# A change to a kernel

A Trainium2 kernel in Tile for eight cores. Each change is traced through the code before it is run; then its result is given, and at the end why.

## The inputs

From the reference program:

~~~python
D_MODEL = 1024
BATCH = 1
SEQ = 512
DEPTH = 2
N_MIXERS = 2
N_A = (DEPTH + 1) // 2
N_B = DEPTH // 2
D_RNN = D_MODEL
LRU_BLOCKS = 16
LRU_BW = D_RNN // LRU_BLOCKS
LRU_CONV = 4
LRU_C = 8.0
RWKV_N = 64
RWKV_H = D_MODEL // RWKV_N
R_DECAY = 64
R_AAA = 64
R_GATE = 160
GN_EPS = 64e-5
D_FF = 3 * D_MODEL
FFN_CONV = 3
RMS_EPS = 1e-6
kernel_name = 'hybrid_rglru_rwkv7_convffn'
~~~

The reference program's inputs, by name, type and shape, before any split over the cores:

~~~text
x: bfloat16 [1, 512, 1024]
lru_norm: bfloat16 [1, 1024]
lru_w_in: bfloat16 [1, 1024, 2048]
lru_b_in: bfloat16 [1, 2048]
lru_conv_w: bfloat16 [1, 4, 1024]
lru_conv_b: bfloat16 [1, 1024]
lru_gate_w: bfloat16 [1, 2, 16, 64, 64]
lru_gate_b: bfloat16 [1, 2, 16, 64]
lru_lambda: bfloat16 [1, 1024]
lru_w_out: bfloat16 [1, 1024, 1024]
lru_b_out: bfloat16 [1, 1024]
rwkv_norm: bfloat16 [1, 1024]
rwkv_mix: bfloat16 [1, 6, 1024]
rwkv_w_rkv: bfloat16 [1, 3, 1024, 1024]
rwkv_w0: bfloat16 [1, 1024]
rwkv_w1: bfloat16 [1, 1024, 64]
rwkv_w2: bfloat16 [1, 64, 1024]
rwkv_a0: bfloat16 [1, 1024]
rwkv_a1: bfloat16 [1, 1024, 64]
rwkv_a2: bfloat16 [1, 64, 1024]
rwkv_g1: bfloat16 [1, 1024, 160]
rwkv_g2: bfloat16 [1, 160, 1024]
rwkv_k_k: bfloat16 [1, 1024]
rwkv_k_a: bfloat16 [1, 1024]
rwkv_r_k: bfloat16 [1, 16, 64]
rwkv_ln_w: bfloat16 [1, 1024]
rwkv_ln_b: bfloat16 [1, 1024]
rwkv_w_out: bfloat16 [1, 1024, 1024]
ffn_norm: bfloat16 [2, 1024]
ffn_w_up: bfloat16 [2, 1024, 6144]
ffn_conv_w: bfloat16 [2, 3, 3072]
ffn_conv_b: bfloat16 [2, 3072]
ffn_w_down: bfloat16 [2, 3072, 1024]
final_norm: bfloat16 [1024]
~~~

## The kernel

This version passes the check below. Parts that the changes do not touch are left out, as marked.

~~~python
import concourse.bass as bass
from concourse import mybir
ACT = mybir.ActivationFunctionType
OP = mybir.AluOpType
BF = mybir.dt.bfloat16
F32 = mybir.dt.float32
I32 = mybir.dt.int32
CORES = ("core_a", "core_b", "hbm")
GROUPS = [list(range(8))]
AXX = mybir.AxisListType.X
T = 128
NCH = 4
SEQ = 512
KAPPA = 0.5 * 0.6065306597126334
RMS_EPS = 1e-6
GN_EPS = 64e-5
class Ev:
    def __init__(self):
        self.t = None
class Weaver:
    def __init__(self, psum=8):
        self.free = {}
        self.streams = []
        self.psum = psum
    def add(self, gen, prio, t=0.0):
        self.streams.append([gen, prio, t, None])
    def run(self):
        for st in self.streams:
            st[3] = next(st[0], None)
        while self.streams:
            best, bk = None, None
            progressed = False
            for st in list(self.streams):
                req = st[3]
                while req is not None:
                    k = req[0]
                    if k == "set":
                        req[1].t = st[2] + req[2]
                    elif k == "wait":
                        if req[1].t is None:
                            break
                        st[2] = max(st[2], req[1].t)
                    elif k == "acq":
                        if self.psum < req[1]:
                            break
                        self.psum -= req[1]
                    elif k == "rel":
                        self.psum += req[1]
                    elif k == "spawn":
                        self.streams.append([req[1], st[1], st[2], next(req[1], None)])
                    else:
                        break
                    progressed = True
                    req = next(st[0], None)
                st[3] = req
                if req is None:
                    self.streams.remove(st)
                    progressed = True
                    continue
                if req[0] in ("wait", "acq"):
                    continue
                start = max(self.free.get(req[0], 0.0), st[2])
                key = (start, st[1])
                if bk is None or key < bk:
                    best, bk = st, key
            if progressed:
                continue
            assert best is not None, "weave: no runnable stream"
            req = best[3]
            end = bk[0] + req[1]
            self.free[req[0]] = end
            best[2] = end + 150.0
            best[3] = next(best[0], None)
def v(*ns):
    return ("V", sum(65 + n / 0.96 for n in ns))
def a(*ns):
    return ("A", sum(170 + n / 1.2 for n in ns))
def p(cols):
    return ("P", cols * 0.5)
def g(*ns):
    return ("G", sum(120 + 2.0 * n for n in ns))
STAGGER = 2000.0
SEND = ("G", 60)
def input_shard_spec():
    last = lambda n: tuple([None] * (n - 1) + [CORES])
    return {
# ... lines 87 to 94 left out
        "rwkv_w_out": last(3), "ffn_norm": last(2), "ffn_conv_w": last(3),
        "ffn_conv_b": last(2), "ffn_w_down": last(3), "final_norm": last(1),
    }
def kernel(tc, ins, outs):
    nc = tc.nc
    ins = {k: v[tuple(slice(None) for _ in v.shape)] for k, v in ins.items()}
    V, A, PE, GP, SY = nc.vector, nc.scalar, nc.tensor, nc.gpsimd, nc.sync
    out = outs[0]
    pid = SY.partition_id()
    from contextlib import ExitStack
    es = ExitStack()
    with es:
        wv = Weaver()
# ... lines 108 to 113 left out
        def PS(shape, dt=F32):
            return pp.tile(shape, dt, name="ps", tag="ps")
        def ct(shape, dt, name):
            return cp.tile(shape, dt, name=name)
        def wt(shape, dt, name, bufs=2):
            return cur[0].tile(shape, dt, name=name, tag=name, bufs=bufs)
        def lt(shape, dt, name):
            return lp.tile(shape, dt, name=name, bufs=1)
        x = ins["x"]
        xt = [lt([128, 1024], BF, f"xt{c}") for c in range(NCH)]
        SY.dma_start(out=xt[0][:], in_=x[0, 0:T, :])
        A.dma_start(out=xt[1][:], in_=x[0, T:2 * T, :])
        rows = {}
        vraw = [lt([64, 128], BF, "vraw0"), lt([64, 128], BF, "vraw1")]
        nrow = [0, 0]
        def vrow(name, ap, n, eng, k):
            r0 = nrow[k]
            eng.dma_start(out=vraw[k][r0:r0 + n, :], in_=ap)
            rows[name] = 64 * k + r0
            nrow[k] += n
        def flat(name, p_=128):
            return ins[name].flatten().rearrange("(r p) -> r p", p=p_)
        vrow("lnorm", flat("lru_norm"), 8, GP, 0)
        vrow("lam", flat("lru_lambda"), 1, GP, 0)
        vrow("cw", flat("lru_conv_w"), 4, GP, 0)
        vrow("cb", flat("lru_conv_b"), 1, GP, 0)
        vrow("gb", flat("lru_gate_b"), 2, GP, 0)
        vrow("b_out", flat("lru_b_out"), 1, GP, 0)
        w_in = lt([128, 8, 256], BF, "w_in")
        wi = ins["lru_w_in"][0].rearrange("(r p) c -> p r c", p=128)
        SY.dma_start(out=w_in[:, :, 128:256], in_=wi[:, :, bass.ds(pid * 128 + 1024, 128)])
        SY.dma_start(out=w_in[:, :, 0:128], in_=wi[:, :, bass.ds(pid * 128, 128)])
        vrow("b_y", flat("lru_b_in")[bass.ds(pid, 1), :], 1, SY, 0)
        vrow("b_x", flat("lru_b_in")[bass.ds(pid + 8, 1), :], 1, SY, 0)
        gwbd = ct([128, 2, 128], BF, "gwbd")
        V.memset(gwbd[:], 0.0)
        for n in range(2):
            A.dma_start(out=gwbd[64 * n:64 * n + 64, :, 64 * n:64 * n + 64],
                        in_=ins["lru_gate_w"][0, :, n].rearrange("g c d -> c g d"))
        for c in range(2, NCH):
            A.dma_start(out=xt[c][:], in_=x[0, c * T:(c + 1) * T, :])
        xo = lt([128, NCH, 128], BF, "xo")
        SY.dma_start(out=xo[:], in_=x[0, :, bass.ds(pid * 128, 128)].rearrange("(c p) d -> p c d", p=128))
        vrow("fcw", flat("ffn_conv_w"), 18, GP, 1)
        vrow("fnorm", flat("ffn_norm"), 2, GP, 1)
        vrow("rnorm", flat("rwkv_norm"), 1, GP, 1)
        vrow("mix", flat("rwkv_mix"), 6, GP, 1)
        vrow("w0", flat("rwkv_w0"), 1, GP, 1)
        vrow("a0", flat("rwkv_a0"), 1, GP, 1)
        vrow("k_k", flat("rwkv_k_k"), 1, GP, 1)
        vrow("k_a", flat("rwkv_k_a"), 1, GP, 1)
        vrow("r_k", flat("rwkv_r_k"), 1, GP, 1)
        vrow("ln_w", flat("rwkv_ln_w"), 1, GP, 1)
        vrow("ln_b", flat("rwkv_ln_b"), 1, GP, 1)
        vrow("fin", flat("final_norm"), 1, GP, 1)
        w_lo = ct([128, 8, 128], BF, "w_lo")
        SY.dma_start(out=w_lo[:], in_=ins["lru_w_out"][0].rearrange("(r p) c -> p r c", p=128))
        fcb = ct([1, 6 * 128], BF, "fcb")
        A.dma_start(out=fcb[:], in_=ins["ffn_conv_b"].flatten().rearrange("(o p) -> o p", o=1))
        w_up, w_dn = [], []
        def load_ffn(l):
            u = ct([128, 8, 768], BF, f"w_up{l}")
            src = ins["ffn_w_up"][l].rearrange("(r p) c -> p r c", p=128)
            SY.dma_start(out=u[:, :, 0:384], in_=src[:, :, bass.ds(pid * 384, 384)])
            SY.dma_start(out=u[:, :, 384:768], in_=src[:, :, bass.ds(pid * 384 + 3072, 384)])
            d = ct([128, 24, 128], BF, f"w_dn{l}")
            SY.dma_start(out=d[:], in_=ins["ffn_w_down"][l].rearrange("(r p) c -> p r c", p=128))
            w_up.append(u)
            w_dn.append(d)
        load_ffn(0)
        l1w = ct([128, 8, 288], BF, "l1w")
        SY.dma_start(out=l1w[:, :, 0:64], in_=ins["rwkv_w1"][0].rearrange("(r p) c -> p r c", p=128))
        SY.dma_start(out=l1w[:, :, 64:128], in_=ins["rwkv_a1"][0].rearrange("(r p) c -> p r c", p=128))
        SY.dma_start(out=l1w[:, :, 128:288], in_=ins["rwkv_g1"][0].rearrange("(r p) c -> p r c", p=128))
        w_rkv = ct([128, 3, 8, 128], BF, "w_rkv")
        for s in range(3):
            SY.dma_start(out=w_rkv[:, s], in_=ins["rwkv_w_rkv"][0, s].rearrange("(r p) c -> p r c", p=128))
        l2w = ct([128, 4, 128], BF, "l2w")
        V.memset(l2w[:], 0.0)
        SY.dma_start(out=l2w[0:64, 0, :], in_=ins["rwkv_w2"][0])
        SY.dma_start(out=l2w[64:128, 1, :], in_=ins["rwkv_a2"][0])
        SY.dma_start(out=l2w[:, 2, :], in_=ins["rwkv_g2"][0, 0:128])
        SY.dma_start(out=l2w[0:32, 3, :], in_=ins["rwkv_g2"][0, 128:160])
        w_ro = ct([128, 8, 128], BF, "w_ro")
        SY.dma_start(out=w_ro[:], in_=ins["rwkv_w_out"][0].rearrange("(r p) c -> p r c", p=128))
        load_ffn(1)
        idf = ct([128, 128], F32, "idf")
        GP.memset(idf[:], 0.0)
        GP.affine_select(out=idf[:], in_=idf[:], compare_op=OP.not_equal, fill=1.0, base=0,
                         pattern=[[-1, 128]], channel_multiplier=1)
        idb = ct([128, 128], BF, "idb")
        V.tensor_copy(idb[:], idf[:])
        onesf = ct([128, 128], F32, "onesf")
        V.memset(onesf[:], 1.0)
        onesb = ct([128, 128], BF, "onesb")
        V.memset(onesb[:], 1.0)
        vec = ct([128, 128], F32, "vec")
        def vec_load(k):
            n = nrow[k]
            pv = PS([128, 64], BF)
            PE.transpose(pv[:, 0:n], vraw[k][0:n, :], idb[0:n, 0:n])
            V.tensor_copy(vec[:, 64 * k:64 * k + n], pv[:, 0:n])
        def vc(name, i=0):
            j = rows[name] + i
            return vec[:, j:j + 1]
        vec_load(0)
        dv = ct([128, 16], F32, "dv")
        A.activation(dv[:, 2:3], vc("lam"), ACT.Abs)
        A.activation(dv[:, 3:4], dv[:, 2:3], ACT.Exp, scale=-1.0)
        A.activation(dv[:, 4:5], dv[:, 3:4], ACT.Ln, bias=1.0)
        V.tensor_scalar(dv[:, 0:2], vec[:, rows["gb"]:rows["gb"] + 2], 0.5, None, op0=OP.mult)
        V.tensor_scalar(dv[:, 5:6], vc("lam"), -1.0, 0.0, op0=OP.mult, op1=OP.max)
        V.tensor_tensor(dv[:, 6:7], dv[:, 4:5], dv[:, 5:6], OP.add)
        V.tensor_scalar(dv[:, 7:8], dv[:, 6:7], 4.0, None, op0=OP.mult)
        sp4 = dv[:, 7:8]
        dl = ct([128, 4, 128], BF, "dl")
        w_ing = lt([128, 8, 256], BF, "w_ing")
        def rsq_seed(x_, n):
            h = sp.tile([128, 4], F32, name="rq_h")
            y = sp.tile([128, 4], F32, name="rq_y")
            t = sp.tile([128, 4], F32, name="rq_t")
            ii = sp.tile([128, 4], I32, name="rq_i")
            return h, y, t, ii
        def rsqrt(x_, n):
            h, y, t, ii = rsq_seed(x_, n)
            yield v(1, 1)
            V.tensor_scalar(ii[:, 0:n], x_.bitcast(I32), 1, None, op0=OP.logical_shift_right)
            V.tensor_scalar(h[:, 0:n], x_, -0.5, None, op0=OP.mult)
            yield v(1)
            V.tensor_scalar(y[:, 0:n].bitcast(I32), ii[:, 0:n], -1, 0x5f3759df, op0=OP.mult, op1=OP.add)
            for it in range(3 if n == 1 else 2):
                if n == 1:
                    yield v(1)
                    V.tensor_scalar(t[:, 0:1], y[:, 0:1], y[:, 0:1], h[:, 0:1], op0=OP.mult, op1=OP.mult)
                    yield v(1)
                    V.tensor_scalar(y[:, 0:1], t[:, 0:1], 1.5, y[:, 0:1], op0=OP.add, op1=OP.mult)
                    if it == 1:
                        break
                else:
                    yield v(1)
                    V.tensor_tensor(t[:, 0:n], y[:, 0:n], y[:, 0:n], OP.mult)
                    yield v(1)
                    V.tensor_tensor(t[:, 0:n], t[:, 0:n], h[:, 0:n], OP.mult)
                    yield v(1)
                    V.scalar_tensor_tensor(y[:, 0:n], t[:, 0:n], 1.5, y[:, 0:n], op0=OP.add, op1=OP.mult)
            return y
# ... lines 260 to 263 left out
        fhid = [big, big]
        mixg = big
        lin = [ct([128, 8, 48], BF, f"lin{c}") for c in range(NCH)]
        lall = [ct([128, 8, 48], BF, f"lall{c}") for c in range(NCH)]
        rhid = [ct([128, 8, T], BF, f"rhid{c}") for c in range(NCH)]
        fin = hF[0]
        allbufs = (hidL + [b for s in stat for b in s] + [b for s in hF for b in s]
                   + big + lin + lall + rhid)
        cc = es.enter_context(tc.collective(replica_groups=GROUPS, shared_outs=[b[:] for b in allbufs],
                                            sems=len(allbufs) + 3 * NCH))
        semi = [0]
        def xchg(dst, src, **kw):
            s = cc.sems[semi[0]]
            semi[0] += 1
            inc = cc.remote_dma_broadcast_einops(dst, src, remote_sem=s, **kw)
            cc.wait_inc(s, inc, acquire=[dst])
        def allgather(dst, src):
            xchg(dst, src, repeat="R p f -> S p R f")
        X = ct([128, NCH, T], F32, "X")
        h0 = lt([128, 8, SEQ], BF, "h0")
        U = ct([128, 3 + SEQ], BF, "U")
        V.memset(U[:, 0:3], 0.0)
        HS = ct([128, SEQ], F32, "HS")
        evh0 = [Ev() for _ in range(NCH)]
        evU = [Ev() for _ in range(2)]
        evHS = [Ev() for _ in range(2)]
        evL = [Ev() for _ in range(2)]
        evX = Ev()
        evW = Ev()
        TL = 256
        def g_x0(c):
            ss = wt([128, 1], F32, "ss0", 4)
            if c % 2 == 0:
                junk = wt([128, 1024], BF, "junk", 1)
                yield a(1024)
                A.activation(junk[:], xt[c][:], ACT.Square, accum_out=ss[:])
            else:
                junk = wt([128, 1024], BF, "junk2", 1)
                yield v(1024)
                V.tensor_tensor_reduce(junk[:], xt[c][:], xt[c][:], 1.0, 0.0, op0=OP.mult, op1=OP.add, accum_out=ss[:])
            ms = wt([128, 1], F32, "ms0", 4)
            yield v(1)
            V.tensor_scalar(ms[:], ss[:], 1.0 / 1024, RMS_EPS, op0=OP.mult, op1=OP.add)
            y = yield from rsqrt(ms[:], 1)
            xs = wt([128, 1024], BF, "xs0")
            yield v(256)
            V.tensor_scalar(xs[:], xt[c][:], y[:, 0:1], None, op0=OP.mult)
            yield ("acq", 1)
            pt = PS([128, 8, T], BF)
            yield p(1024)
            for r in range(8):
                PE.transpose(pt[:, r, :], xs[:, r * 128:(r + 1) * 128], idb[:])
            yield v(512)
            V.tensor_copy(h0[:, 4:8, c * T:(c + 1) * T], pt[:, 4:8, :])
            A.copy(h0[:, 0:4, c * T:(c + 1) * T], pt[:, 0:4, :])
            yield ("rel", 1)
            yield ("set", evh0[c], 200)
        def g_w():
            yield ("V", 500)
            for j in range(4):
                V.tensor_scalar(dl[:, j, :], idb[:], vc("cw", j), None, op0=OP.mult)
            yield ("V", 1600)
            for r in range(8):
                V.tensor_scalar(w_ing[:, r, :], w_in[:, r, :], vc("lnorm", r), None, op0=OP.mult)
            yield ("set", evW, 100)
            yield ("acq", 1)
            px = PS([128, NCH, T], BF)
            yield p(512)
            for c in range(NCH):
                PE.transpose(px[:, c, :], xo[:, c, :], idb[:])
            yield a(512)
            A.copy(X[:], px[:])
            yield ("rel", 1)
            yield ("set", evX, 100)
        def g_lru(c):
            t0 = c * TL
            for k in (2 * c, 2 * c + 1):
                yield ("wait", evh0[k])
            yield ("wait", evW)
            yield ("acq", 2)
            pu = PS([128, 2, TL])
            for j in (1, 0):
                yield p(8 * TL)
                for r in range(8):
                    PE.matmul(pu[:, j, :], lhsT=w_ing[:, r, j * 128:(j + 1) * 128], rhs=h0[:, r, t0:t0 + TL],
                              start=r == 0, stop=r == 7)
            yield v(TL)
            V.tensor_scalar(U[:, 3 + t0:3 + t0 + TL], pu[:, 1, :], vc("b_x"), None, op0=OP.add)
            yield ("set", evU[c], 0)
            if c > 0:
                yield ("wait", evU[c - 1])
# ... lines 355 to 403 left out
            V.tensor_tensor_scan(HS[:, t0:t0 + TL], sr[:, 1, :], b2[:],
                                 0.0 if c == 0 else HS[:, t0 - 1:t0], op0=OP.mult, op1=OP.add)
            yield ("set", evHS[c], 0)
            ho = wt([128, TL], BF, "ho")
            yield v(TL)
            V.tensor_tensor(ho[:], HS[:, t0:t0 + TL], yb[:], OP.mult)
            yield SEND
            allgather(hidL[c][:], ho[:])
            yield ("set", evL[c], 2700)
        w1 = Weaver()
        for c in range(NCH):
            w1.add(g_x0(c), c)
        w1.add(g_w(), 5)
        for c in range(2):
            w1.add(g_lru(c), 10 + c)
        w1.run()
        vec_load(1)
        df = ct([128, 18, 128], BF, "df")
        for j in range(18):
            GP.tensor_scalar(df[:, j, :], idb[:], vc("fcw", j), None, op0=OP.mult)
        ti = wt([128, 64], I32, "ti", 1)
        si = wt([128, 64], I32, "si", 1)
        GP.iota(ti[:], pattern=[[1, 64]], base=0, channel_multiplier=0)
        GP.iota(si[:], pattern=[[0, 64]], base=0, channel_multiplier=1)
        V.tensor_scalar(si[:], si[:], 63, None, op0=OP.bitwise_and)
        tf_ = wt([128, 64], F32, "tf_", 1)
        sf_ = wt([128, 64], F32, "sf_", 1)
        V.tensor_copy(tf_[:], ti[:])
        V.tensor_copy(sf_[:], si[:])
        mQK = ct([128, 4, 64], BF, "mQK")
        for j in range(4):
            V.tensor_tensor(mQK[:, j, :], tf_[:], sf_[:], OP.is_gt if j % 2 == 0 else OP.is_ge)
        I64 = ct([128, 64], BF, "I64")
        V.tensor_tensor(I64[:], tf_[:], sf_[:], OP.is_equal)
        xi = wt([128, 64], I32, "xi", 1)
        V.tensor_tensor(xi[:], ti[:], si[:], OP.bitwise_xor)
        mlv = ct([128, 6, 64], BF, "mlv")
        for l in range(6):
            xs_ = wt([128, 64], I32, "xs_")
            V.tensor_scalar(xs_[:], xi[:], l, None, op0=OP.logical_shift_right)
            xf_ = wt([128, 64], F32, "xf_")
            V.tensor_copy(xf_[:], xs_[:])
            V.tensor_scalar(mlv[:, l, :], xf_[:], 1.0, None, op0=OP.is_equal)
        mA = ct([128, 2, 64], BF, "mA")
        lowm = wt([128, 64], BF, "lowm", 1)
        V.tensor_tensor(lowm[:], tf_[:], sf_[:], OP.is_lt)
        V.tensor_tensor(mA[:, 0, :], mlv[:, 0, :], lowm[:], OP.mult)
        V.tensor_tensor(mA[:, 1, :], mlv[:, 0, :], mQK[:, 0, :], OP.mult)
        bo = ct([128, 128], BF, "bo")
        V.memset(bo[:], 0.0)
        V.memset(bo[0:64, 0:64], 1.0)
        V.memset(bo[64:128, 64:128], 1.0)
        boc = ct([128, 2], BF, "boc")
        V.memset(boc[:], 0.0)
        V.memset(boc[0:64, 0:1], 1.0)
        V.memset(boc[64:128, 1:2], 1.0)
        V.tensor_scalar(dv[:, 8:9], vc("w0"), 0.5, None, op0=OP.mult)
        V.tensor_scalar(dv[:, 9:10], vc("a0"), 0.5, None, op0=OP.mult)
        V.tensor_scalar(dv[:, 10:11], vc("k_a"), 0.5, None, op0=OP.mult)
        V.tensor_scalar(dv[:, 11:12], vc("k_a"), -0.5, 1.0, op0=OP.mult, op1=OP.add)
        pg = PS([128, 1])
        PE.matmul(pg[:], lhsT=l2w[:, 2, :], rhs=onesb[:, 0:1], start=True, stop=False)
        PE.matmul(pg[:], lhsT=l2w[:, 3, :], rhs=onesb[:, 0:1], start=False, stop=True)
        V.tensor_scalar(dv[:, 12:13], pg[:], 0.5, None, op0=OP.mult)
        lru_es.close()
        cur[0] = es.enter_context(tc.sbuf_pool(name="work", bufs=2, reuse_waits="tile"))
        def norm_send(n, c, ev):
            s = wt([128, T], BF, "nsq", 4)
            yield a(T)
            A.activation(s[:], X[:, c, :], ACT.Square)
            yield ("acq", 1)
            pn = PS([128, 1])
            yield p(16)
            PE.matmul(pn[:], lhsT=s[:], rhs=onesb[:, 0:1], start=True, stop=True)
            sv = wt([128, 1], F32, "nsv", 4)
            yield v(1)
            V.tensor_scalar(sv[:], pn[:], 128 * RMS_EPS, None, op0=OP.add)
            yield ("rel", 1)
            yield SEND
            xchg(stat[n][c][:].rearrange("p (r o) -> p r o", o=1), sv[:], repeat="R p o -> S p R o")
            yield ("set", ev, 1300)
        def norm_rstd(n, c):
            m = wt([128, 1], F32, "nm", 4)
            yield v(8)
            V.tensor_reduce(m[:], stat[n][c][:], axis=AXX, op=OP.add)
            y = yield from rsqrt(m[:], 1)
            return y
        def norm_bc(n, c):
            y = yield from norm_rstd(n, c)
            dg = wt([128, T], F32, "dg", 2)
            yield v(T / 2)
            V.tensor_scalar(dg[:], idf[:], y[:, 0:1], 32.0, op0=OP.mult, op1=OP.mult)
            yield ("acq", 1)
            pb_ = PS([128, T])
            yield p(4 * T)
            PE.matmul(pb_[:], lhsT=onesf[:], rhs=dg[:], start=True, stop=True)
            return pb_
        Gt = [ct([128, 3, 2 + SEQ], BF, f"Gt{l}") for l in range(2)]
        for l in range(2):
            GP.memset(Gt[l][:, :, 0:2], 0.0)
        evG = [[Ev() for _ in range(NCH)] for l in range(2)]
        def ffn(l, c, n, evs):
            yield ("wait", evs)
            pb_ = yield from norm_bc(n, c)
            h_ = wt([128, T], BF, "fh", 4)
            yield v(T)
            V.scalar_tensor_tensor(h_[:], X[:, c, :], vc("fnorm", l), pb_[:], op0=OP.mult, op1=OP.mult)
            yield ("rel", 1)
            yield SEND
            allgather(hF[l][c][:], h_[:])
            e1 = Ev()
            yield ("set", e1, 2000)
            yield ("wait", e1)
            h = hF[l][c]
            yield ("acq", 3)
            pgate = PS([128, 3, T])
            pup = PS([128, 3, T])
            for f in range(3):
                yield p(8 * T)
                for r in range(8):
                    PE.matmul(pgate[:, f, :], lhsT=w_up[l][:, r, f * 128:(f + 1) * 128], rhs=h[:, r, :],
                              start=r == 0, stop=r == 7)
            yield a(384)
            A.copy(Gt[l][:, :, 2 + c * T:2 + (c + 1) * T], pgate[:])
            yield ("set", evG[l][c], 0)
            for f in range(3):
                yield p(8 * T)
                for r in range(8):
                    PE.matmul(pup[:, f, :], lhsT=w_up[l][:, r, 384 + f * 128:384 + (f + 1) * 128], rhs=h[:, r, :],
                              start=r == 0, stop=r == 7)
            if c > 0:
# ... lines 535 to 537 left out
            for f in range(3):
                PE.matmul(pcv[:, f, :], lhsT=fcb[:, (l * 3 + f) * 128:(l * 3 + f + 1) * 128], rhs=onesb[0:1, 0:T],
                          start=True, stop=False)
                for k in range(3):
                    PE.matmul(pcv[:, f, :], lhsT=df[:, l * 9 + k * 3 + f, :], rhs=Gt[l][:, f, c * T + k:c * T + k + T],
                              start=False, stop=k == 2)
            ge = wt([128, 3, T], BF, "ge")
            yield a(384)
# ... lines 546 to 548 left out
            V.tensor_tensor(fo[:], pup[:], ge[:], OP.mult)
            yield ("rel", 3)
            yield SEND
            allgather(fhid[l][c][:].rearrange("p r f t -> p r (f t)"), fo[:].rearrange("p f t -> p (f t)"))
            e2 = Ev()
            yield ("set", e2, 3500)
            yield ("wait", e2)
            yield ("acq", 1)
            pd = PS([128, T])
            i = 0
            for r in range(8):
                yield p(3 * T)
                for f in range(3):
                    PE.matmul(pd[:], lhsT=w_dn[l][:, r * 3 + f, :], rhs=fhid[l][c][:, r, f, :], start=i == 0, stop=i == 23)
                    i += 1
            yield v(T)
            V.tensor_tensor(X[:, c, :], X[:, c, :], pd[:], OP.add)
            yield ("rel", 1)
        H1 = ct([128, 1 + SEQ], BF, "H1")
        GP.memset(H1[:, 0:1], 0.0)
        cs = ct([128, 1 + SEQ], F32, "cs")
        GP.memset(cs[:, 0:1], 0.0)
        lh = [ct([128, 3, 16], BF, f"lh{c}") for c in range(NCH)]
        for c in range(NCH):
            GP.memset(lh[c][:], 0.0)
        evH1 = [Ev() for _ in range(NCH)]
        evcs = [Ev() for _ in range(NCH)]
        evS = [Ev() for _ in range(NCH)]
        st = [dict() for _ in range(NCH)]
        HP = [slice(0, 64), slice(64, 128)]
        v3 = lambda ap: ap.rearrange("p (s t) -> p s t", s=2)
        def g_lora(c, ev_in, evE, evTA):
# ... lines 581 to 583 left out
            li = lin[c][:].rearrange("p r (j t) -> p r j t", j=3)
            yield ("acq", 1)
            pl = PS([128, 3, 16])
            yield ("P", 32 * 30)
            for r in range(8):
                PE.matmul(pl[0:64, 0, :], lhsT=l1w[:, r, 0:64], rhs=li[:, r, 0, :], start=r == 0, stop=r == 7)
            for r in range(8):
                PE.matmul(pl[64:128, 0, :], lhsT=l1w[:, r, 64:128], rhs=li[:, r, 1, :], start=r == 0, stop=r == 7)
            for r in range(8):
                PE.matmul(pl[:, 1, :], lhsT=l1w[:, r, 128:256], rhs=li[:, r, 2, :], start=r == 0, stop=r == 7)
            for r in range(8):
                PE.matmul(pl[0:32, 2, :], lhsT=l1w[:, r, 256:288], rhs=li[:, r, 2, :], start=r == 0, stop=r == 7)
# ... lines 596 to 624 left out
            yield ("rel", 1)
            yield ("set", evTA, 0)
            if c > 0:
                yield ("wait", evcs[c - 1])
            yield v(2 * T)
            V.tensor_tensor_scan(cs[:, 1 + t0:1 + t0 + T], tw[:], onesf[:], cs[:, t0:t0 + 1], op0=OP.add, op1=OP.add)
            yield ("set", evcs[c], 0)
            csd = wt([128, 2, 65], F32, "csd")
            dm = wt([128, 2], F32, "dm")
            yield v(65, 65, 1)
            for s in range(2):
                b = t0 + 64 * s
                V.tensor_scalar(csd[:, s, :], cs[:, b:b + 65], cs[:, b + 32:b + 33], None, op0=OP.subtract)
            lo_ = 1 if c == 0 else 0
            b = t0 + 32 + 64 * lo_
            V.tensor_tensor(dm[:, lo_:2], cs[:, b:t0 + 128:64], cs[:, b - 64:t0 + 64:64], OP.subtract)
            E = wt([128, 2, 65], F32, "E", 3)
            F = wt([128, 2, 64], F32, "F", 3)
            sc = wt([128, 2], F32, "sc", 4)
            yield ("A", 1700)
            A.activation(E[:], csd[:], ACT.Exp, scale=-KAPPA)
            A.activation(F[:], csd[:, :, 1:65], ACT.Exp, scale=KAPPA)
            A.activation(sc[:, lo_:2], dm[:, lo_:2], ACT.Exp, scale=-KAPPA)
            s_.update(E=E, F=F, sc=sc)
            yield ("set", evE, 0)
        def rwkv(c, evs):
            s_ = st[c]
            t0 = c * T
            yield ("wait", evs)
            pb_ = yield from norm_bc(1, c)
            yield v(T)
            V.scalar_tensor_tensor(H1[:, 1 + t0:1 + t0 + T], X[:, c, :], vc("rnorm"), pb_[:], op0=OP.mult, op1=OP.mult)
            yield ("rel", 1)
            yield ("set", evH1[c], 0)
            if c > 0:
                yield ("wait", evH1[c - 1])
# ... lines 661 to 665 left out
            for j in range(3):
                V.scalar_tensor_tensor(lo[:, :, j, :], xx[:].rearrange("p (s t) -> p s t", s=8), vc("mix", 3 + j),
                                       H1[:, 1 + t0:1 + t0 + T].rearrange("p (s t) -> p s t", s=8),
                                       op0=OP.mult, op1=OP.add)
            yield SEND
            xchg(lin[c][:], lo[:].rearrange("p s j t -> p s (j t)"), rearrange="R p S f -> S p R f")
            ev_in, evE, evTA = Ev(), Ev(), Ev()
            yield ("set", ev_in, 1600)
            yield ("spawn", g_lora(c, ev_in, evE, evTA))
            mo = wt([128, 3, T], BF, "mo", 4)
            yield v(T, T, T)
            for j in range(3):
                V.scalar_tensor_tensor(mo[:, j, :], xx[:], vc("mix", j), H1[:, 1 + t0:1 + t0 + T], op0=OP.mult, op1=OP.add)
            yield SEND
            allgather(mixg[c][:].rearrange("p r j t -> p r (j t)"), mo[:].rearrange("p j t -> p (j t)"))
            e = Ev()
            yield ("set", e, 3500)
            yield ("wait", e)
            yield ("acq", 2)
            pr = PS([128, 3, T])
            for s in (1, 0, 2):
                yield p(8 * T)
                for r in range(8):
                    PE.matmul(pr[:, s, :], lhsT=w_rkv[:, s, r, :], rhs=mixg[c][:, r, s, :], start=r == 0, stop=r == 7)
            ksq = wt([128, T], BF, "ksq")
            yield a(T)
            A.activation(ksq[:], pr[:, 1, :], ACT.Square, scale=vc("k_k"))
            rkv = wt([128, 3, T], F32, "rkv", 3)
            yield a(384)
            A.copy(rkv[:], pr[:])
            rr, kr, vr = rkv[:, 0, :], rkv[:, 1, :], rkv[:, 2, :]
            yield ("rel", 1)
            pn = PS([128, 2])
            yield p(16)
            PE.matmul(pn[:], lhsT=ksq[:], rhs=boc[:], start=True, stop=True)
            vv = wt([128, T], BF, "vv", 3)
            yield g(T)
# ... lines 703 to 705 left out
            V.tensor_scalar(n2[:], pn[:], 1e-24, None, op0=OP.max)
            rn = yield from rsqrt(n2[:], 2)
            rne = wt([128, 2, 64], F32, "rne")
            yield v(T)
            V.tensor_copy(rne[:], rn[:, 0:2].unsqueeze(2).to_broadcast([128, 2, 64]))
            pnb = PS([128, T])
            yield p(4 * T)
            PE.matmul(pnb[:], lhsT=rne[:].rearrange("p h c -> p (h c)"), rhs=idf[:], start=True, stop=True)
            kk = wt([128, T], F32, "kk")
            yield v(T)
            V.scalar_tensor_tensor(kk[:], kr, vc("k_k"), pnb[:], op0=OP.mult, op1=OP.mult)
            yield ("rel", 1)
            yield ("wait", evTA)
            ta = s_["ta"]
# ... lines 720 to 731 left out
            E, F = s_["E"], s_["F"]
            AR = wt([128, 2, T], BF, "AR", 3)
# ... lines 734 to 767 left out
            MM = wt([128, 2, 2, 64], BF, "MM", 6)
# ... lines 769 to 778 left out
            Q = wt([128, 2, 4, 64], BF, "Qm", 3)
# ... lines 780 to 805 left out
            def g_z(ev):
                yield ("acq", 1)
                pz = PS([128, 2, 64])
                yield p(256)
                for s in range(2):
                    for h in range(2):
                        hp = HP[h]
                        PE.matmul(pz[hp, s, :], lhsT=Q[hp, s, 2, :], rhs=tks[hp, 0, s, :], start=True, stop=True)
                yield a(128)
                A.copy(z[:], pz[:])
                yield ("rel", 1)
                yield ("set", ev, 0)
            evZ = Ev()
            yield ("spawn", g_z(evZ))
            for l in range(5):
# ... lines 821 to 846 left out
                MM = M2
# ... lines 848 to 856 left out
            WU = wt([128, 2, 2, 64], BF, "WU", 3)
# ... lines 858 to 868 left out
            GQ = wt([128, 2, 2, 64], BF, "GQ", 3)
# ... lines 870 to 1006 left out
~~~

## The check

Each version is built for the chip and then run in the instruction-level simulator with its race detector on. The run must end, and the outputs must be finite and agree with the reference within bounds. A version can fail by a data race, a semaphore race, a deadlock, NaN or inf, wrong values, a read of memory that it has not written, or a refusal by the build. The simulator fills memory that was never written with NaN and refuses most reads of bytes that still belong to an earlier tile. Tile gives a tile its slot at its first write; tiles of one tag take their slots in the order in which the code first writes them, while other ready work may be reordered; a deadlock over slots is found when the kernel is built.

## Change 1, to the kernel above

~~~diff
--- before.py
+++ after.py
@@ -121,8 +121,8 @@
             return lp.tile(shape, dt, name=name, bufs=1)
         x = ins["x"]
         xt = [lt([128, 1024], BF, f"xt{c}") for c in range(NCH)]
-        SY.dma_start(out=xt[0][:], in_=x[0, 0:T, :])
-        A.dma_start(out=xt[1][:], in_=x[0, T:2 * T, :])
+        for c in range(NCH):
+            (SY if c % 2 == 0 else A).dma_start(out=xt[c][:], in_=x[0, c * T:(c + 1) * T, :])
         rows = {}
         vraw = [lt([64, 128], BF, "vraw0"), lt([64, 128], BF, "vraw1")]
         nrow = [0, 0]
@@ -133,6 +133,14 @@
             nrow[k] += n
         def flat(name, p_=128):
             return ins[name].flatten().rearrange("(r p) -> r p", p=p_)
+        idf = ct([128, 128], F32, "idf")
+        GP.memset(idf[:], 0.0)
+        GP.affine_select(out=idf[:], in_=idf[:], compare_op=OP.not_equal, fill=1.0, base=0,
+                         pattern=[[-1, 128]], channel_multiplier=1)
+        ti = wt([128, 64], I32, "ti", 1)
+        si = wt([128, 64], I32, "si", 1)
+        GP.iota(ti[:], pattern=[[1, 64]], base=0, channel_multiplier=0)
+        GP.iota(si[:], pattern=[[0, 64]], base=0, channel_multiplier=1)
         vrow("lnorm", flat("lru_norm"), 8, GP, 0)
         vrow("lam", flat("lru_lambda"), 1, GP, 0)
         vrow("cw", flat("lru_conv_w"), 4, GP, 0)
@@ -141,17 +149,15 @@
         vrow("b_out", flat("lru_b_out"), 1, GP, 0)
         w_in = lt([128, 8, 256], BF, "w_in")
         wi = ins["lru_w_in"][0].rearrange("(r p) c -> p r c", p=128)
+        vrow("b_y", flat("lru_b_in")[bass.ds(pid, 1), :], 1, SY, 0)
+        vrow("b_x", flat("lru_b_in")[bass.ds(pid + 8, 1), :], 1, SY, 0)
         SY.dma_start(out=w_in[:, :, 128:256], in_=wi[:, :, bass.ds(pid * 128 + 1024, 128)])
         SY.dma_start(out=w_in[:, :, 0:128], in_=wi[:, :, bass.ds(pid * 128, 128)])
-        vrow("b_y", flat("lru_b_in")[bass.ds(pid, 1), :], 1, SY, 0)
-        vrow("b_x", flat("lru_b_in")[bass.ds(pid + 8, 1), :], 1, SY, 0)
         gwbd = ct([128, 2, 128], BF, "gwbd")
         V.memset(gwbd[:], 0.0)
         for n in range(2):
             A.dma_start(out=gwbd[64 * n:64 * n + 64, :, 64 * n:64 * n + 64],
                         in_=ins["lru_gate_w"][0, :, n].rearrange("g c d -> c g d"))
-        for c in range(2, NCH):
-            A.dma_start(out=xt[c][:], in_=x[0, c * T:(c + 1) * T, :])
         xo = lt([128, NCH, 128], BF, "xo")
         SY.dma_start(out=xo[:], in_=x[0, :, bass.ds(pid * 128, 128)].rearrange("(c p) d -> p c d", p=128))
         vrow("fcw", flat("ffn_conv_w"), 18, GP, 1)
@@ -170,43 +176,90 @@
         SY.dma_start(out=w_lo[:], in_=ins["lru_w_out"][0].rearrange("(r p) c -> p r c", p=128))
         fcb = ct([1, 6 * 128], BF, "fcb")
         A.dma_start(out=fcb[:], in_=ins["ffn_conv_b"].flatten().rearrange("(o p) -> o p", o=1))
-        w_up, w_dn = [], []
+        w_up = [ct([128, 8, 768], BF, f"w_up{l}") for l in range(2)]
+        w_dn = [ct([128, 24, 128], BF, f"w_dn{l}") for l in range(2)]
+        l1w = ct([128, 8, 288], BF, "l1w")
+        w_rkv = ct([128, 3, 8, 128], BF, "w_rkv")
+        l2w = ct([128, 4, 128], BF, "l2w")
+        w_ro = ct([128, 8, 128], BF, "w_ro")
+        def load_up(l, h):
+            src = ins["ffn_w_up"][l].rearrange("(r p) c -> p r c", p=128)
+            SY.dma_start(out=w_up[l][:, :, 384 * h:384 * h + 384], in_=src[:, :, bass.ds(pid * 384 + 3072 * h, 384)])
+        def load_dn(l, r):
+            SY.dma_start(out=w_dn[l][:, 6 * r:6 * r + 6, :],
+                         in_=ins["ffn_w_down"][l].rearrange("(r p) c -> p r c", p=128)[:, 6 * r:6 * r + 6, :])
         def load_ffn(l):
-            u = ct([128, 8, 768], BF, f"w_up{l}")
-            src = ins["ffn_w_up"][l].rearrange("(r p) c -> p r c", p=128)
-            SY.dma_start(out=u[:, :, 0:384], in_=src[:, :, bass.ds(pid * 384, 384)])
-            SY.dma_start(out=u[:, :, 384:768], in_=src[:, :, bass.ds(pid * 384 + 3072, 384)])
-            d = ct([128, 24, 128], BF, f"w_dn{l}")
-            SY.dma_start(out=d[:], in_=ins["ffn_w_down"][l].rearrange("(r p) c -> p r c", p=128))
-            w_up.append(u)
-            w_dn.append(d)
+            for h in range(2):
+                load_up(l, h)
+            for r in range(4):
+                load_dn(l, r)
+        def load_rwkv():
+            SY.dma_start(out=l1w[:, :, 0:64], in_=ins["rwkv_w1"][0].rearrange("(r p) c -> p r c", p=128))
+            SY.dma_start(out=l1w[:, :, 64:128], in_=ins["rwkv_a1"][0].rearrange("(r p) c -> p r c", p=128))
+            SY.dma_start(out=l1w[:, :, 128:288], in_=ins["rwkv_g1"][0].rearrange("(r p) c -> p r c", p=128))
+            SY.dma_start(out=l2w[0:64, 0, :], in_=ins["rwkv_w2"][0])
+            SY.dma_start(out=l2w[64:128, 1, :], in_=ins["rwkv_a2"][0])
+            SY.dma_start(out=l2w[:, 2, :], in_=ins["rwkv_g2"][0, 0:128])
+            SY.dma_start(out=l2w[0:32, 3, :], in_=ins["rwkv_g2"][0, 128:160])
         load_ffn(0)
-        l1w = ct([128, 8, 288], BF, "l1w")
-        SY.dma_start(out=l1w[:, :, 0:64], in_=ins["rwkv_w1"][0].rearrange("(r p) c -> p r c", p=128))
-        SY.dma_start(out=l1w[:, :, 64:128], in_=ins["rwkv_a1"][0].rearrange("(r p) c -> p r c", p=128))
-        SY.dma_start(out=l1w[:, :, 128:288], in_=ins["rwkv_g1"][0].rearrange("(r p) c -> p r c", p=128))
-        w_rkv = ct([128, 3, 8, 128], BF, "w_rkv")
-        for s in range(3):
-            SY.dma_start(out=w_rkv[:, s], in_=ins["rwkv_w_rkv"][0, s].rearrange("(r p) c -> p r c", p=128))
-        l2w = ct([128, 4, 128], BF, "l2w")
         V.memset(l2w[:], 0.0)
-        SY.dma_start(out=l2w[0:64, 0, :], in_=ins["rwkv_w2"][0])
-        SY.dma_start(out=l2w[64:128, 1, :], in_=ins["rwkv_a2"][0])
-        SY.dma_start(out=l2w[:, 2, :], in_=ins["rwkv_g2"][0, 0:128])
-        SY.dma_start(out=l2w[0:32, 3, :], in_=ins["rwkv_g2"][0, 128:160])
-        w_ro = ct([128, 8, 128], BF, "w_ro")
-        SY.dma_start(out=w_ro[:], in_=ins["rwkv_w_out"][0].rearrange("(r p) c -> p r c", p=128))
-        load_ffn(1)
-        idf = ct([128, 128], F32, "idf")
-        GP.memset(idf[:], 0.0)
-        GP.affine_select(out=idf[:], in_=idf[:], compare_op=OP.not_equal, fill=1.0, base=0,
-                         pattern=[[-1, 128]], channel_multiplier=1)
+        load_rwkv()
+        late = ([("rkv", s) for s in range(3)] + [("ro", 0)] + [("up", 0), ("up", 1)]
+                + [("dn", r) for r in range(4)])
+        def gate_load(src):
+            if not late:
+                return
+            kind, i = late.pop(0)
+            if kind == "rkv":
+                GP.tensor_copy(w_rkv[:, i, 0, 0:1], src)
+                SY.dma_start(out=w_rkv[:, i], in_=ins["rwkv_w_rkv"][0, i].rearrange("(r p) c -> p r c", p=128))
+            elif kind == "ro":
+                GP.tensor_copy(w_ro[:, 0, 0:1], src)
+                SY.dma_start(out=w_ro[:], in_=ins["rwkv_w_out"][0].rearrange("(r p) c -> p r c", p=128))
+            elif kind == "up":
+                GP.tensor_copy(w_up[1][:, 0, 384 * i:384 * i + 1], src)
+                load_up(1, i)
+            else:
+                GP.tensor_copy(w_dn[1][:, 6 * i, 0:1], src)
+                load_dn(1, i)
         idb = ct([128, 128], BF, "idb")
         V.tensor_copy(idb[:], idf[:])
         onesf = ct([128, 128], F32, "onesf")
         V.memset(onesf[:], 1.0)
         onesb = ct([128, 128], BF, "onesb")
         V.memset(onesb[:], 1.0)
+        V.tensor_scalar(si[:], si[:], 63, None, op0=OP.bitwise_and)
+        tf_ = wt([128, 64], F32, "tf_", 1)
+        sf_ = wt([128, 64], F32, "sf_", 1)
+        V.tensor_copy(tf_[:], ti[:])
+        V.tensor_copy(sf_[:], si[:])
+        mQK = ct([128, 4, 64], BF, "mQK")
+        for j in range(4):
+            V.tensor_tensor(mQK[:, j, :], tf_[:], sf_[:], OP.is_gt if j % 2 == 0 else OP.is_ge)
+        I64 = ct([128, 64], BF, "I64")
+        V.tensor_tensor(I64[:], tf_[:], sf_[:], OP.is_equal)
+        xi = wt([128, 64], I32, "xi", 1)
+        V.tensor_tensor(xi[:], ti[:], si[:], OP.bitwise_xor)
+        mlv = ct([128, 6, 64], BF, "mlv")
+        for l in range(6):
+            xs_ = wt([128, 64], I32, "xs_")
+            V.tensor_scalar(xs_[:], xi[:], l, None, op0=OP.logical_shift_right)
+            xf_ = wt([128, 64], F32, "xf_")
+            V.tensor_copy(xf_[:], xs_[:])
+            V.tensor_scalar(mlv[:, l, :], xf_[:], 1.0, None, op0=OP.is_equal)
+        mA = ct([128, 2, 64], BF, "mA")
+        lowm = wt([128, 64], BF, "lowm", 1)
+        V.tensor_tensor(lowm[:], tf_[:], sf_[:], OP.is_lt)
+        V.tensor_tensor(mA[:, 0, :], mlv[:, 0, :], lowm[:], OP.mult)
+        V.tensor_tensor(mA[:, 1, :], mlv[:, 0, :], mQK[:, 0, :], OP.mult)
+        bo = ct([128, 128], BF, "bo")
+        V.memset(bo[:], 0.0)
+        V.memset(bo[0:64, 0:64], 1.0)
+        V.memset(bo[64:128, 64:128], 1.0)
+        boc = ct([128, 2], BF, "boc")
+        V.memset(boc[:], 0.0)
+        V.memset(boc[0:64, 0:1], 1.0)
+        V.memset(boc[64:128, 1:2], 1.0)
         vec = ct([128, 128], F32, "vec")
         def vec_load(k):
             n = nrow[k]
@@ -291,40 +344,51 @@
         evX = Ev()
         evW = Ev()
         TL = 256
-        def g_x0(c):
-            ss = wt([128, 1], F32, "ss0", 4)
-            if c % 2 == 0:
-                junk = wt([128, 1024], BF, "junk", 1)
-                yield a(1024)
-                A.activation(junk[:], xt[c][:], ACT.Square, accum_out=ss[:])
-            else:
-                junk = wt([128, 1024], BF, "junk2", 1)
-                yield v(1024)
-                V.tensor_tensor_reduce(junk[:], xt[c][:], xt[c][:], 1.0, 0.0, op0=OP.mult, op1=OP.add, accum_out=ss[:])
-            ms = wt([128, 1], F32, "ms0", 4)
+        def g_x0(k):
+            ss = wt([128, 2], F32, "ss0", 2)
+            yield a(1024)
+            junk = wt([128, 1024], BF, "junk", 1)
+            A.activation(junk[:], xt[2 * k][:], ACT.Square, accum_out=ss[:, 0:1])
+            junk = wt([128, 1024], BF, "junk2", 1)
+            yield v(1024)
+            V.tensor_tensor_reduce(junk[:], xt[2 * k + 1][:], xt[2 * k + 1][:], 1.0, 0.0, op0=OP.mult, op1=OP.add,
+                                   accum_out=ss[:, 1:2])
+            ms = wt([128, 2], F32, "ms0", 2)
             yield v(1)
             V.tensor_scalar(ms[:], ss[:], 1.0 / 1024, RMS_EPS, op0=OP.mult, op1=OP.add)
-            y = yield from rsqrt(ms[:], 1)
-            xs = wt([128, 1024], BF, "xs0")
-            yield v(256)
-            V.tensor_scalar(xs[:], xt[c][:], y[:, 0:1], None, op0=OP.mult)
-            yield ("acq", 1)
-            pt = PS([128, 8, T], BF)
-            yield p(1024)
-            for r in range(8):
-                PE.transpose(pt[:, r, :], xs[:, r * 128:(r + 1) * 128], idb[:])
-            yield v(512)
-            V.tensor_copy(h0[:, 4:8, c * T:(c + 1) * T], pt[:, 4:8, :])
-            A.copy(h0[:, 0:4, c * T:(c + 1) * T], pt[:, 0:4, :])
-            yield ("rel", 1)
-            yield ("set", evh0[c], 200)
+            y = yield from rsqrt(ms[:], 2)
+            xs = []
+            for i in range(2):
+                xs.append(wt([128, 1024], BF, "xs0"))
+                yield v(300)
+                V.tensor_scalar(xs[i][:], xt[2 * k + i][:], y[:, i:i + 1], None, op0=OP.mult)
+            for i in range(2):
+                c = 2 * k + i
+                for hf in range(2):
+                    yield ("acq", 1)
+                    pt = PS([128, 4, T], BF)
+                    yield p(512)
+                    for r in range(4):
+                        PE.transpose(pt[:, r, :], xs[i][:, (4 * hf + r) * 128:(4 * hf + r + 1) * 128], idb[:])
+                    dst = h0[:, 4 * hf:4 * hf + 4, c * T:(c + 1) * T]
+                    if hf:
+                        yield v(512)
+                        V.tensor_copy(dst, pt[:])
+                    else:
+                        yield a(512)
+                        A.copy(dst, pt[:])
+                    yield ("rel", 1)
+                yield ("set", evh0[c], 200)
         def g_w():
             yield ("V", 500)
             for j in range(4):
                 V.tensor_scalar(dl[:, j, :], idb[:], vc("cw", j), None, op0=OP.mult)
-            yield ("V", 1600)
+            yield ("V", 1000)
             for r in range(8):
-                V.tensor_scalar(w_ing[:, r, :], w_in[:, r, :], vc("lnorm", r), None, op0=OP.mult)
+                if r < 3:
+                    A.activation(w_ing[:, r, :], w_in[:, r, :], ACT.Copy, scale=vc("lnorm", r))
+                else:
+                    V.tensor_scalar(w_ing[:, r, :], w_in[:, r, :], vc("lnorm", r), None, op0=OP.mult)
             yield ("set", evW, 100)
             yield ("acq", 1)
             px = PS([128, NCH, T], BF)
@@ -411,8 +475,8 @@
             allgather(hidL[c][:], ho[:])
             yield ("set", evL[c], 2700)
         w1 = Weaver()
-        for c in range(NCH):
-            w1.add(g_x0(c), c)
+        for k in range(2):
+            w1.add(g_x0(k), k)
         w1.add(g_w(), 5)
         for c in range(2):
             w1.add(g_lru(c), 10 + c)
@@ -421,50 +485,10 @@
         df = ct([128, 18, 128], BF, "df")
         for j in range(18):
             GP.tensor_scalar(df[:, j, :], idb[:], vc("fcw", j), None, op0=OP.mult)
-        ti = wt([128, 64], I32, "ti", 1)
-        si = wt([128, 64], I32, "si", 1)
-        GP.iota(ti[:], pattern=[[1, 64]], base=0, channel_multiplier=0)
-        GP.iota(si[:], pattern=[[0, 64]], base=0, channel_multiplier=1)
-        V.tensor_scalar(si[:], si[:], 63, None, op0=OP.bitwise_and)
-        tf_ = wt([128, 64], F32, "tf_", 1)
-        sf_ = wt([128, 64], F32, "sf_", 1)
-        V.tensor_copy(tf_[:], ti[:])
-        V.tensor_copy(sf_[:], si[:])
-        mQK = ct([128, 4, 64], BF, "mQK")
-        for j in range(4):
-            V.tensor_tensor(mQK[:, j, :], tf_[:], sf_[:], OP.is_gt if j % 2 == 0 else OP.is_ge)
-        I64 = ct([128, 64], BF, "I64")
-        V.tensor_tensor(I64[:], tf_[:], sf_[:], OP.is_equal)
-        xi = wt([128, 64], I32, "xi", 1)
-        V.tensor_tensor(xi[:], ti[:], si[:], OP.bitwise_xor)
-        mlv = ct([128, 6, 64], BF, "mlv")
-        for l in range(6):
-            xs_ = wt([128, 64], I32, "xs_")
-            V.tensor_scalar(xs_[:], xi[:], l, None, op0=OP.logical_shift_right)
-            xf_ = wt([128, 64], F32, "xf_")
-            V.tensor_copy(xf_[:], xs_[:])
-            V.tensor_scalar(mlv[:, l, :], xf_[:], 1.0, None, op0=OP.is_equal)
-        mA = ct([128, 2, 64], BF, "mA")
-        lowm = wt([128, 64], BF, "lowm", 1)
-        V.tensor_tensor(lowm[:], tf_[:], sf_[:], OP.is_lt)
-        V.tensor_tensor(mA[:, 0, :], mlv[:, 0, :], lowm[:], OP.mult)
-        V.tensor_tensor(mA[:, 1, :], mlv[:, 0, :], mQK[:, 0, :], OP.mult)
-        bo = ct([128, 128], BF, "bo")
-        V.memset(bo[:], 0.0)
-        V.memset(bo[0:64, 0:64], 1.0)
-        V.memset(bo[64:128, 64:128], 1.0)
-        boc = ct([128, 2], BF, "boc")
-        V.memset(boc[:], 0.0)
-        V.memset(boc[0:64, 0:1], 1.0)
-        V.memset(boc[64:128, 1:2], 1.0)
         V.tensor_scalar(dv[:, 8:9], vc("w0"), 0.5, None, op0=OP.mult)
         V.tensor_scalar(dv[:, 9:10], vc("a0"), 0.5, None, op0=OP.mult)
         V.tensor_scalar(dv[:, 10:11], vc("k_a"), 0.5, None, op0=OP.mult)
         V.tensor_scalar(dv[:, 11:12], vc("k_a"), -0.5, 1.0, op0=OP.mult, op1=OP.add)
-        pg = PS([128, 1])
-        PE.matmul(pg[:], lhsT=l2w[:, 2, :], rhs=onesb[:, 0:1], start=True, stop=False)
-        PE.matmul(pg[:], lhsT=l2w[:, 3, :], rhs=onesb[:, 0:1], start=False, stop=True)
-        V.tensor_scalar(dv[:, 12:13], pg[:], 0.5, None, op0=OP.mult)
         lru_es.close()
         cur[0] = es.enter_context(tc.sbuf_pool(name="work", bufs=2, reuse_waits="tile"))
         def norm_send(n, c, ev):
@@ -525,6 +549,8 @@
                               start=r == 0, stop=r == 7)
             yield a(384)
             A.copy(Gt[l][:, :, 2 + c * T:2 + (c + 1) * T], pgate[:])
+            if l == 0:
+                gate_load(Gt[0][:, 0, 2 + c * T:3 + c * T])
             yield ("set", evG[l][c], 0)
             for f in range(3):
                 yield p(8 * T)
@@ -553,6 +579,8 @@
             e2 = Ev()
             yield ("set", e2, 3500)
             yield ("wait", e2)
+            if l == 0:
+                gate_load(fhid[0][c][:, 0, 0, 0:1])
             yield ("acq", 1)
             pd = PS([128, T])
             i = 0
@@ -650,6 +678,15 @@
         def rwkv(c, evs):
             s_ = st[c]
             t0 = c * T
+            if c == 0:
+                yield ("acq", 1)
+                pg = PS([128, 1])
+                yield p(16)
+                PE.matmul(pg[:], lhsT=l2w[:, 2, :], rhs=onesb[:, 0:1], start=True, stop=False)
+                PE.matmul(pg[:], lhsT=l2w[:, 3, :], rhs=onesb[:, 0:1], start=False, stop=True)
+                yield v(1)
+                V.tensor_scalar(dv[:, 12:13], pg[:], 0.5, None, op0=OP.mult)
+                yield ("rel", 1)
             yield ("wait", evs)
             pb_ = yield from norm_bc(1, c)
             yield v(T)
@@ -693,6 +730,7 @@
             rkv = wt([128, 3, T], F32, "rkv", 3)
             yield a(384)
             A.copy(rkv[:], pr[:])
+            gate_load(rkv[:, 0, 0:1])
             rr, kr, vr = rkv[:, 0, :], rkv[:, 1, :], rkv[:, 2, :]
             yield ("rel", 1)
             pn = PS([128, 2])
~~~

### Trace

1. The diff, hunk by hunk.
- The four `xt` loads go out early, alternating SY and A.
- `idf`, `ti` and `si` (tags at bufs 1) move ahead of the `vrow` loads. `b_y`/`b_x` move ahead of the `w_in` loads.
- `w_up`, `w_dn`, `l1w`, `w_rkv`, `l2w` and `w_ro` become tiles first and loads later. `w_dn` loads in four slices of 6. `late` holds 10 loads, released by `gate_load` with a one-column GP copy.
- The masks, `bo` and `boc` move up.
- `g_x0` takes two chunks per stream: `ss`, `ms` are [128,2], `xs0` is held twice, `pt` is [128,4,T].
- `g_w` puts three of eight scalings on ScalarE.
- `w1` gets two `g_x0` streams. `pg` moves into `rwkv(0)`.
- Gates are added in `ffn` (twice, l == 0) and in `rwkv` (once).

2. `xt`: c=0 SY, 1 A, 2 SY, 3 A, rows 0:128 up to 384:512. All four are written once. `vraw[0]`: lnorm 8, lam 1, cw 4, cb 1, gb 2, b_out 1 give 17 rows, then b_y at 17 and b_x at 18. These are the same rows as before, and `vec_load(0)` still follows.

3. Moved constants. `idf` is written by GP before `V.tensor_copy(idb[:], idf[:])`. `ti`/`si` are written by iota before the bitwise_and; `tf_`, `sf_`, `xi`, `mlv[:,0]` and `mQK[:,0]` all precede the `mA` lines. Every name read is produced above its read, and Tile orders GP against V. `wt` needs `cur[0]`. Its setup lies in lines left out; the printed definition of `wt` precedes the moved calls. The tiles stay in the pool closed by `lru_es.close()`, with no reader among them after it: the later code uses only the `ct` masks.

4. `l2w`: the memset precedes `load_rwkv()` in the code, so the four DMAs overwrite zeros and `l2w[32:128, 3]` remains zero for the `pg` matmul. `l1w` columns 0:64, 64:128, 128:288 are all loaded. `w_dn[0]`: r=0..3 covers 0:6, 6:12, 12:18, 18:24, all 24. `load_up` with h=1 uses offset `pid*384+3072`, columns 384:768, as before.

5. `g_x0(0)`: ScalarE fills `ss[:,0:1]` from `xt[0]`, V fills `ss[:,1:2]` from `xt[1]`; `ms` reads both. `g_x0(1)` uses xt[2], xt[3]. `rsqrt` with n=2 takes the tensor branch for `it` 0 and 1: two Newton steps, as many as the n=1 branch, which breaks at `it == 1`. The tiles are 4 wide, so 0:2 fits. `y[:, i:i+1]` is an fp32 [128,1] scalar. Values match.

6. Does `xs0` (bufs 2) deadlock? The natural order is k0x0, k0x1, k1x0, k1x1. k1x0 needs k0x0's transposes, which need only `xs`, `idb` and a PSUM slot. In the worst weave, k0x0, k1x0, k0x1, k1x1, the third write waits for the k0x0 transposes, which do not read k0x1. They can be ordered ahead as ready PE work. PSUM slots are freed by copies that depend on transposes alone. Each `pt` is 4*128*2 = 1024 bytes, one bank, and only two are needed to free one `xs`. No cycle results.

7. The `pt` groups: hf=0 fills `h0[:, 0:4]` by ScalarE, hf=1 fills 4:8 by V, for c = 0,1,2,3. `evh0[c]` is set for all four, so `g_lru` is released. Each bank is read by one engine after its transposes. The transposes write unit-step bf16 runs of 128, even and aligned, which the Trainium skill (PSUM page) gives as the form where each element lands at its own address.

8. `A.activation(w_ing..., ACT.Copy, scale=vc(...))`: scale is an SBUF [128,1] fp32 operand, and the ScalarE page allows such scales. The result is w_in times lnorm for r 0..2, and V does 3..7. All eight rows are written before the matmuls.

9. `pg`: `rwkv(0)` acquires one bank, runs two matmuls with start then stop, copies out, releases. `dv[:,12:13]` is then written before `g_lora(0)` is spawned. Printed lines show no reader of column 12 before it; g_lora and g_bonus are partly left out.

10. Gates, operand legality: sources are `Gt[0]`, `fhid`, `rkv`, all SBUF, so GP never touches PSUM. The DMA overwrites the copied column, a write after write on the same tile that Tile orders. Bytes end as the true weights.

11. Does every gated load occur before its reader in code order? Calls available: 4 chunks * 2 in ffn(0) plus 4 in rwkv = 12, at least 10. Pops 1–3 are w_rkv. ffn(0,0) gives two; the third is ffn(0,1)'s `Gt` gate. `rwkv(0)` reads w_rkv after the stat exchange (1300) and mixg (3500) following ffn(0,0)'s end, while the constant `STAGGER` is 2000; chunk is left out, so the exact weave is unseen. `w_ro` is pop 4. `w_up[1]` needs 5 and 6. The last `w_dn[1]` slice is pop 10, reached after at most eight ffn pops and two rwkv pops. ffn(1,0) reaches w_dn after the whole long rwkv(0) body and three more exchanges, by which time rwkv(1)'s `rkv` copy should be emitted. The margin looks wide.

12. The gate on `fhid[0][c][:, 0, 0, 0:1]` adds a reader to `big[c]`, which peers later overwrite through `mixg[c]`. Is that read finished before a peer writes? The old readers were PE matmuls, tied to `pd`, `X`, `norm_send` and the stat exchange that every peer needs before its mixg. The GP copy is outside that data chain. It depends on `wait_inc(..., acquire=[dst])` and is ready as soon as the data arrive. The stat exchange, whose `SEND` is charged to "G", is ready only after 24 matmuls, the X update, Square, a matmul and a V op. The copy therefore precedes it in code, and on the Pool queue if that queue issues the send. The GPSIMD page warns that consecutive Pool instructions are no barrier between Q7 cores, so strict completion rests on the detector's treatment of queue order. The margin is several microseconds plus the peer's norm and mix work. This remains possible, not shown.

13. The copy into `w_rkv`/`w_ro`/`w_up[1]`/`w_dn[1]` finds no earlier user of the column it writes, so it cannot hold the Pool queue on anything but its source. The source is produced by work earlier in the code, so the Pool's later sends are not caught in a cycle.

14. Weighing: the moved constants, the paired norm, the split loads and `pg` all close. First residual risk is the cross-core reuse of `big[c]` under the new GP read; second is a gated weight read before its load in the hidden weave. The riskiest new access is the `fhid` gate, closed most plausibly by the later `SEND` of `norm_send`, which every peer's `mixg` depends on. The forecast is a pass.

Verdict before the run: it passes the check (chance of passing: 77 in 100).

### Result

The version failed with a data race.

~~~text
concourse.bass_interp.WorkerRaceCondition: Worker process crashed during simulation: 2 (exit code 1), 3 (exit code 1), 4 (exit code 1), 5 (exit code 1), 6 (exit code 1), 7 (exit code 1), 8 (exit code 1)
Worker 2 raised bass_rust.RaceCondition: Multi-core race on big0_286: prior op issued by core 1, current op issued by core 0 (detected on core 1)
WRITE(big0_286) without proper synchronization with prior op READ(big0_286) which is core 1 Pool instruction #57, but this WRITE is only synchronized with core 1 Pool instructions through #44.
Prior Instruction I-855 :  PL TensorCopy wait:S[DMAHOSTGEN2_88]>=48 out=[dt.bfloat16@w_rkv_165_set+2048:[[3072, 128], [1, 1]]] in=[dt.bfloat16@big0_286_set:[[3072, 128], [1, 1]]]  update:S[Pool_88]++1 layer=timed_kernel
Current Instruction I-1175 :  PL RemoteDMABroadcastHostgenTriggerAnt wait:S[Pool_88]>=34 out=[dt.bfloat16@big0_286_set:[[3072, 128], [1, 3072]]] in=[dt.bfloat16@mo_1163_set:[[384, 128], [1, 384]]] contiguous_bytes=768 remote_sem=118 remote_sem_name=collective_17_88 local_sem_update=SyncUpdate(sync_type='semaphore', id=177, ant_name='DMAHOSTGEN2_88', update_mode='sem-add-imm', update_value=16, update_reg=None) src_stride_d=0 src_stride_i=262144 src_stride_j=0 dst_stride_s=768 dst_stride_i=262144 dst_stride_j=0 dim_i=128 dim_j=1 dst_shared=False cce=0 cce_dtype=0 replica_group_size=8 port_peer_o [cut]
Prior Instruction Traceback:
File "kernel.py", line 1043, in kernel
wv.run()
File "kernel.py", line 54, in run
req = next(st[0], None)
File "kernel.py", line 1010, in chunk
yield from ffn(0, c, 0, e[0])
File "kernel.py", line 583, in ffn
gate_load(fhid[0][c][:, 0, 0, 0:1])
File "kernel.py", line 214, in gate_load
GP.tensor_copy(w_rkv[:, i, 0, 0:1], src)
~~~

## Trying a fix

Step 12 found this. Core 1's Pool #57 (I-855) is the `fhid` gate reading `big0_286` into `w_rkv`; core 0's I-1175 broadcasts `mo` into it, ordered only through core 1's Pool #44. A local source, `X` after its update, keeps the pacing without reading a shared buffer.

~~~diff
--- before.py
+++ after.py
@@ -580,6 +580,4 @@
             yield ("set", e2, 3500)
             yield ("wait", e2)
-            if l == 0:
-                gate_load(fhid[0][c][:, 0, 0, 0:1])
             yield ("acq", 1)
             pd = PS([128, T])
@@ -592,4 +590,6 @@
             yield v(T)
             V.tensor_tensor(X[:, c, :], X[:, c, :], pd[:], OP.add)
+            if l == 0:
+                gate_load(X[:, c, 0:1])
             yield ("rel", 1)
         H1 = ct([128, 1 + SEQ], BF, "H1")
~~~

`X` is local, so Tile orders its next write after the Pool copy and no peer can overwrite the source. The other gates read `Gt[0]` and `rkv`, also local. The gate count stays twelve for ten loads, but each moved gate comes after the down projection. The new risk is a weave in which `w_rkv` is read before its third load, or another race that the first one hid. Both seem smaller than the fault removed. Chance of passing: 84 in 100.

The patched version passed the check.

The run confirms that `X[:, c, 0:1]` as the source removes the race, and that the order of the gates still serves the weight reads; it was not run on a chip. The patch cures the fault. It gives up an early release: each moved gate now opens only after the down projection and the `X` update. No other printed gate reads a buffer that peers write.

## Why change 1 failed

The rule is the message's: a remote write must be synchronised with the prior read. No semaphore reports `big[c]` free, so only what fed this core's later sends protected it: the matmuls into `pd`, `X`, the Square and `sv`.

The element is only a timing token, overwritten by the weight DMA. On a chip the stale or new value would be harmless, and only the checker objects.

The trace in hindsight. Step 12 found the exact pair, then let it go: "The copy therefore precedes it in code, and on the Pool queue if that queue issues the send". Code order was taken for an ordering edge, and "several microseconds" for a margin; a race detector counts neither. Step 12 itself noted that the copy "is outside that data chain", and the Trainium skill's GPSIMD page says an instruction's completion does not hold back the next Pool instruction. That, with `mixg = big`, was enough to forecast a data race. Step 14 repeats the error by naming `norm_send`'s `SEND` as the closing line: that send waits for `sv`, not for the copy.

Step 11 counts the calls and loads correctly, but its order of the first pops is false: it gives the first two to `ffn(0, 0)` and the third to the `Gt` gate of `ffn(0, 1)`. The message's copy reads `big0`, so it is the second gate of `ffn(0, 0)`, and its output at offset 2048, counted in elements, is `w_rkv[:, 2, 0, 0:1]`, the third pop. Another gate therefore came between the two of `ffn(0, 0)`, most likely the `Gt` gate of `ffn(0, 1)`. Its second fear, a weight read before its load, is not in the report; the patched version keeps the same number of calls but moves one later in each `ffn(0, c)`, and it passed.

To carry over. When a change adds a local read of a buffer that peers overwrite, check that the message the peers wait for before writing is itself ordered after that read's completion, through a result of the read or through another wait on it. An earlier place in the code or on the Pool queue does not give that order, and neither does elapsed time.
